# Finer hand-off of softmax probabilities to the transposes, and reordering of the attention tails against the recurrence set-up and the convolution variance

A Trainium2 kernel in raw Bass, reviewed for correctness before it was run.

## The reference

~~~python
import jax, jax.numpy as jnp
from jax import lax
import numpy as np
import math
D_MODEL = 1024
BATCH = 1
SEQ = 256
DEPTH = 2
ATTN_HEADS = 8
ATTN_HEAD_DIM = 64
ATTN_WIDTH = ATTN_HEADS * ATTN_HEAD_DIM
IDX_HEADS = 4
IDX_HEAD_DIM = 64
MAX_TOPK = 256
Q_BLOCK = 128
HGRN_HEADS = 4
HGRN_KEY_DIM = 128
HGRN_VAL_DIM = 128
HGRN_F_WIDTH = HGRN_HEADS * HGRN_KEY_DIM
HGRN_WIDTH = HGRN_HEADS * HGRN_VAL_DIM
HGRN_CHUNK = 64
D_FF = -(-8 * D_MODEL // (3 * 256)) * 256
ROPE_THETA = 10000.0
EPS = 1e-6
IN_WIDTHS = (ATTN_WIDTH, ATTN_WIDTH, ATTN_WIDTH,
             IDX_HEADS * IDX_HEAD_DIM, IDX_HEAD_DIM, IDX_HEADS,
             HGRN_F_WIDTH, HGRN_F_WIDTH, HGRN_WIDTH, HGRN_WIDTH,
             D_MODEL, D_MODEL)
D_IN = sum(IN_WIDTHS)
def rmsnorm(x, g):
    xf = x.astype(jnp.float32)
    xf = xf * lax.rsqrt(jnp.mean(xf * xf, axis=-1, keepdims=True) + EPS)
    return xf.astype(x.dtype) * g
def rope_tables(positions, dim):
    inv = ROPE_THETA ** (-jnp.arange(0, dim, 2, dtype=jnp.float32) / dim)
    ang = positions.astype(jnp.float32)[..., None] * inv
    return jnp.cos(ang)[:, :, None, :], jnp.sin(ang)[:, :, None, :]
def apply_rope(x, cos, sin):
    half = x.shape[-1] // 2
    x1 = x[..., :half].astype(jnp.float32)
    x2 = x[..., half:].astype(jnp.float32)
    return jnp.concatenate([x1 * cos - x2 * sin, x2 * cos + x1 * sin], axis=-1).astype(x.dtype)
def dsa_attention(q, k, v, qi, ki, wi):
    B, T, H, Dh = q.shape
    topk = min(MAX_TOPK, T // 4)
    nb = T // Q_BLOCK
    scale = Dh ** -0.5
    key_pos = jnp.arange(T)
    ki32 = ki.astype(jnp.float32)
    gather = jax.vmap(lambda a, i: a[i])
    def to_blocks(a):
        return a.reshape((B, nb, Q_BLOCK) + a.shape[2:]).swapaxes(0, 1)
    def block_fn(args):
        qb, qib, wib, start = args
        qpos = start + jnp.arange(Q_BLOCK)
        visible = key_pos[None, :] <= qpos[:, None]
        rel = jax.nn.relu(jnp.einsum('bqhd,bsd->bqhs', qib.astype(jnp.float32), ki32))
        score = jnp.einsum('bqh,bqhs->bqs', wib.astype(jnp.float32), rel)
        score = jnp.where(visible[None], score, -jnp.inf)
        _, idx = lax.top_k(score, topk)
        k_sel = gather(k, idx).astype(jnp.float32)
        v_sel = gather(v, idx).astype(jnp.float32)
        logits = jnp.einsum('bqhd,bqkhd->bhqk', qb.astype(jnp.float32), k_sel) * scale
        valid = idx <= qpos[None, :, None]
        logits = jnp.where(valid[:, None], logits, -jnp.inf)
        p = jax.nn.softmax(logits, axis=-1)
        return jnp.einsum('bhqk,bqkhd->bqhd', p, v_sel).astype(q.dtype)
    starts = jnp.arange(nb) * Q_BLOCK
    out = lax.map(block_fn, (to_blocks(q), to_blocks(qi), to_blocks(wi), starts))
    return out.swapaxes(0, 1).reshape(B, T, H * Dh)
def hgrn2_chunked(q, k, v, log_f):
    B, T, H, dk = q.shape
    dv = v.shape[-1]
    C = HGRN_CHUNK
    nc = T // C
    def chunks(a):
        return a.reshape(B, nc, C, H, a.shape[-1]).transpose(1, 0, 3, 2, 4)
    b = jnp.cumsum(chunks(log_f), axis=3)
    causal = jnp.tril(jnp.ones((C, C), dtype=bool))
    def step(S, xs):
        qc, kc, vc, bc = xs
        inter = jnp.einsum('bhtd,bhde->bhte', qc * jnp.exp(bc), S)
        diff = bc[:, :, :, None, :] - bc[:, :, None, :, :]
        decay = jnp.exp(jnp.where(causal[:, :, None], diff, -jnp.inf))
        A = jnp.einsum('bhtd,bhsd,bhtsd->bhts', qc, kc, decay)
        intra = jnp.einsum('bhts,bhse->bhte', A, vc)
        b_last = bc[:, :, -1:, :]
        S = jnp.exp(b_last[:, :, 0, :])[..., None] * S + jnp.einsum(
            'bhsd,bhse->bhde', kc * jnp.exp(b_last - bc), vc)
        return S, inter + intra
    S0 = jnp.zeros((B, H, dk, dv), jnp.float32)
    _, o = lax.scan(step, S0, (chunks(q), chunks(k), chunks(v), b))
    return o.transpose(1, 0, 3, 2, 4).reshape(B, T, H, dv)
def first_inputs(seed: int = 0) -> dict:
    key = jax.random.key(seed)
    ks = jax.random.split(key, 16)
    f32 = jnp.float32
    x = jax.random.normal(ks[0], (BATCH, SEQ, D_MODEL), f32)
    offset = jax.random.randint(ks[1], (BATCH, 1), 0, 4096, dtype=jnp.int32)
    positions = offset + jnp.arange(SEQ, dtype=jnp.int32)[None, :]
    res_scale = (2 * DEPTH) ** -0.5
    w_in = jax.random.normal(ks[2], (DEPTH, D_MODEL, D_IN), f32) * D_MODEL ** -0.5
    w_proj_attn = jax.random.normal(ks[3], (DEPTH, ATTN_WIDTH, D_MODEL), f32) * ATTN_WIDTH ** -0.5
    w_proj_hgrn = jax.random.normal(ks[4], (DEPTH, HGRN_WIDTH, D_MODEL), f32) * HGRN_WIDTH ** -0.5
    w_out = jax.random.normal(ks[5], (DEPTH, D_MODEL, D_MODEL), f32) * D_MODEL ** -0.5 * res_scale
    norm_mix = 1.0 + 0.02 * jax.random.normal(ks[6], (DEPTH, D_MODEL), f32)
    norm_ffn = 1.0 + 0.02 * jax.random.normal(ks[7], (DEPTH, D_MODEL), f32)
    q_norm = 1.0 + 0.02 * jax.random.normal(ks[8], (DEPTH, ATTN_HEAD_DIM), f32)
    k_norm = 1.0 + 0.02 * jax.random.normal(ks[9], (DEPTH, ATTN_HEAD_DIM), f32)
    hgrn_norm = 1.0 + 0.02 * jax.random.normal(ks[10], (DEPTH, HGRN_VAL_DIM), f32)
    hgrn_lower_bound = 0.5 * jax.random.normal(ks[11], (DEPTH, HGRN_F_WIDTH), f32)
    w_ffn_in = jax.random.normal(ks[12], (DEPTH, D_MODEL, 2 * D_FF), f32) * D_MODEL ** -0.5
    w_ffn_out = jax.random.normal(ks[13], (DEPTH, D_FF, D_MODEL), f32) * D_FF ** -0.5 * res_scale
    return {"x": x, "positions": positions, "w_in": w_in, "w_proj_attn": w_proj_attn,
            "w_proj_hgrn": w_proj_hgrn, "w_out": w_out, "norm_mix": norm_mix, "norm_ffn": norm_ffn,
            "q_norm": q_norm, "k_norm": k_norm, "hgrn_norm": hgrn_norm,
            "hgrn_lower_bound": hgrn_lower_bound, "w_ffn_in": w_ffn_in, "w_ffn_out": w_ffn_out}
def first_block(x, positions, w_in, w_proj_attn, w_proj_hgrn, w_out, norm_mix, norm_ffn,
              q_norm, k_norm, hgrn_norm, hgrn_lower_bound, w_ffn_in, w_ffn_out):
    B, T, _ = x.shape
    cos, sin = rope_tables(positions, ATTN_HEAD_DIM)
    split_points = list(np.cumsum(IN_WIDTHS)[:-1])
    lb_all = jnp.cumsum(jax.nn.softmax(hgrn_lower_bound.astype(jnp.float32), axis=0), axis=0)
    lb_all = lb_all - lb_all[:1]
    for l in range(DEPTH):
        h = rmsnorm(x, norm_mix[l])
        proj = h @ w_in[l]
        aq, ak, av, iq, ik, iw, hq, hf, hi, hg, ga, gb = jnp.split(proj, split_points, axis=-1)
        aq = apply_rope(rmsnorm(aq.reshape(B, T, ATTN_HEADS, ATTN_HEAD_DIM), q_norm[l]), cos, sin)
        ak = apply_rope(rmsnorm(ak.reshape(B, T, ATTN_HEADS, ATTN_HEAD_DIM), k_norm[l]), cos, sin)
        av = av.reshape(B, T, ATTN_HEADS, ATTN_HEAD_DIM)
        iq = apply_rope(iq.reshape(B, T, IDX_HEADS, IDX_HEAD_DIM), cos, sin) * (IDX_HEAD_DIM ** -0.5)
        ik = apply_rope(ik[:, :, None, :], cos, sin)[:, :, 0, :]
        iw = iw * (IDX_HEADS ** -0.5)
        y_attn = dsa_attention(aq, ak, av, iq, ik, iw)
        lb = lb_all[l].reshape(HGRN_HEADS, HGRN_KEY_DIM)
        hf32 = hf.astype(jnp.float32).reshape(B, T, HGRN_HEADS, HGRN_KEY_DIM)
        log_f = jnp.logaddexp(jnp.log(lb), jnp.log1p(-lb) + jax.nn.log_sigmoid(hf32))
        k_in = -jnp.expm1(log_f)
        q_h = jax.nn.silu(hq.astype(jnp.float32)).reshape(B, T, HGRN_HEADS, HGRN_KEY_DIM)
        v_h = hi.astype(jnp.float32).reshape(B, T, HGRN_HEADS, HGRN_VAL_DIM)
        o = hgrn2_chunked(q_h, k_in, v_h, log_f).astype(x.dtype)
        o = rmsnorm(o, hgrn_norm[l]) * jax.nn.silu(hg.reshape(B, T, HGRN_HEADS, HGRN_VAL_DIM))
        y_hgrn = o.reshape(B, T, HGRN_WIDTH)
        merged = jax.nn.sigmoid(ga) * (y_attn @ w_proj_attn[l]) + jax.nn.sigmoid(gb) * (y_hgrn @ w_proj_hgrn[l])
        x = x + merged @ w_out[l]
        h = rmsnorm(x, norm_ffn[l])
        g, u = jnp.split(h @ w_ffn_in[l], 2, axis=-1)
        x = x + (jax.nn.silu(g) * u) @ w_ffn_out[l]
    return x
DEPTH_2 = 1
D_MIX = D_MODEL
ATTN_WIDTH_2 = D_MIX // 2
HEAD_DIM = 64
N_HEADS = ATTN_WIDTH_2 // HEAD_DIM
CONV_WIDTH = D_MIX - ATTN_WIDTH_2
CONV_GROUPS = CONV_WIDTH // HEAD_DIM
CONV_K = 31
D_IN_2 = 3 * ATTN_WIDTH_2 + N_HEADS + 2 * CONV_WIDTH
D_FF_2 = int(math.ceil((8 * D_MODEL / 3) / 256) * 256)
N_MOD = 6
def rms_norm(x, g):
    xf = x.astype(jnp.float32)
    y = xf * lax.rsqrt(jnp.mean(xf * xf, axis=-1, keepdims=True) + EPS)
    return (y * g.astype(jnp.float32)).astype(x.dtype)
def layer_norm(x, g, b):
    xf = x.astype(jnp.float32)
    mu = jnp.mean(xf, axis=-1, keepdims=True)
    var = jnp.mean(jnp.square(xf - mu), axis=-1, keepdims=True)
    y = (xf - mu) * lax.rsqrt(var + EPS)
    return (y * g.astype(jnp.float32) + b.astype(jnp.float32)).astype(x.dtype)
def fox_attention(q, k, v, log_f):
    B, S, H, Dh = q.shape
    nb = S // Q_BLOCK
    scale = Dh ** -0.5
    cum = jnp.cumsum(log_f, axis=1)
    cum_k = jnp.transpose(cum, (0, 2, 1))[:, :, None, :]
    q_blocks = jnp.transpose(q.reshape(B, nb, Q_BLOCK, H, Dh), (1, 0, 2, 3, 4))
    c_blocks = jnp.transpose(cum.reshape(B, nb, Q_BLOCK, H), (1, 0, 3, 2))
    k_pos = jnp.arange(S, dtype=jnp.int32)
    def one_block(args):
        i, q_blk, c_blk = args
        s = jnp.einsum('bqhd,bkhd->bhqk', q_blk, k).astype(jnp.float32) * scale
        s = s + c_blk[..., None] - cum_k
        q_pos = i * Q_BLOCK + jnp.arange(Q_BLOCK, dtype=jnp.int32)
        mask = k_pos[None, :] <= q_pos[:, None]
        s = jnp.where(mask[None, None], s, -jnp.inf)
        p = jax.nn.softmax(s, axis=-1)
        return jnp.einsum('bhqk,bkhd->bqhd', p.astype(v.dtype), v)
    outs = lax.map(one_block, (jnp.arange(nb, dtype=jnp.int32), q_blocks, c_blocks))
    return jnp.transpose(outs, (1, 0, 2, 3, 4)).reshape(B, S, H * Dh)
def causal_depthwise_conv(u, w, b):
    C = u.shape[-1]
    out = lax.conv_general_dilated(
        u, w[:, None, :].astype(u.dtype), window_strides=(1,), padding=((CONV_K - 1, 0),),
        dimension_numbers=('NWC', 'WIO', 'NWC'), feature_group_count=C)
    return out + b.astype(u.dtype)
def hybrid_mixer(h, w_in, b_f, conv_w, conv_b, conv_ln_g, conv_ln_b, w_o):
    B, S, _ = h.shape
    proj = h @ w_in
    splits = [ATTN_WIDTH_2, 2 * ATTN_WIDTH_2, 3 * ATTN_WIDTH_2, 3 * ATTN_WIDTH_2 + N_HEADS,
              3 * ATTN_WIDTH_2 + N_HEADS + CONV_WIDTH]
    q, k, v, f_logit, conv_val, conv_gate = jnp.split(proj, splits, axis=-1)
    q = q.reshape(B, S, N_HEADS, HEAD_DIM)
    k = k.reshape(B, S, N_HEADS, HEAD_DIM)
    v = v.reshape(B, S, N_HEADS, HEAD_DIM)
    log_f = jax.nn.log_sigmoid((f_logit + b_f).astype(jnp.float32))
    attn = fox_attention(q, k, v, log_f)
    u = conv_val * jax.nn.sigmoid(conv_gate)
    u = causal_depthwise_conv(u, conv_w, conv_b)
    u = jax.nn.silu(layer_norm(u, conv_ln_g, conv_ln_b))
    return jnp.concatenate([attn, u], axis=-1) @ w_o
def swiglu_ffn(h, w_ffn_in, w_ffn_out):
    g, u = jnp.split(h @ w_ffn_in, 2, axis=-1)
    return (jax.nn.silu(g) * u) @ w_ffn_out
def second_inputs(seed: int = 0) -> dict:
    key = jax.random.key(seed)
    ks = jax.random.split(key, 24)
    f32 = jnp.float32
    L, D = DEPTH_2, D_MODEL
    def nrm(k, shape, s):
        return jax.random.normal(k, shape, f32) * s
    x = jax.random.normal(ks[0], (BATCH, SEQ, D), f32)
    c = jax.random.normal(ks[1], (BATCH, D), f32)
    w_in = jnp.concatenate([
        nrm(ks[2], (L, D, 3 * ATTN_WIDTH_2), D ** -0.5),
        nrm(ks[3], (L, D, N_HEADS), 0.5 * D ** -0.5),
        nrm(ks[4], (L, D, 2 * CONV_WIDTH), D ** -0.5),
    ], axis=-1)
    b_f = 2.5 + 0.5 * jax.random.normal(ks[5], (L, N_HEADS), f32)
    conv_w = nrm(ks[6], (L, CONV_K, CONV_WIDTH), CONV_K ** -0.5)
    conv_b = nrm(ks[7], (L, CONV_WIDTH), 0.01)
    conv_ln_g = 1.0 + nrm(ks[8], (L, CONV_WIDTH), 0.05)
    conv_ln_b = nrm(ks[9], (L, CONV_WIDTH), 0.01)
    w_o = nrm(ks[10], (L, D_MIX, D), D_MIX ** -0.5)
    w_ffn_in = nrm(ks[11], (L, D, 2 * D_FF_2), D ** -0.5)
    w_ffn_out = nrm(ks[12], (L, D_FF_2, D), D_FF_2 ** -0.5)
    mix_pre_g = 1.0 + nrm(ks[13], (L, D), 0.05)
    mix_post_g = 1.0 + nrm(ks[14], (L, D), 0.05)
    ffn_pre_g = 1.0 + nrm(ks[15], (L, D), 0.05)
    ffn_post_g = 1.0 + nrm(ks[16], (L, D), 0.05)
    ada_w = nrm(ks[17], (L, D, N_MOD * D), 0.5 * D ** -0.5)
    ada_b = nrm(ks[18], (L, N_MOD * D), 0.01)
    return {"x": x, "c": c, "w_in": w_in, "b_f": b_f, "conv_w": conv_w, "conv_b": conv_b,
            "conv_ln_g": conv_ln_g, "conv_ln_b": conv_ln_b, "w_o": w_o,
            "w_ffn_in": w_ffn_in, "w_ffn_out": w_ffn_out,
            "mix_pre_g": mix_pre_g, "mix_post_g": mix_post_g,
            "ffn_pre_g": ffn_pre_g, "ffn_post_g": ffn_post_g,
            "ada_w": ada_w, "ada_b": ada_b}
def second_block(x, c, w_in, b_f, conv_w, conv_b, conv_ln_g, conv_ln_b, w_o,
              w_ffn_in, w_ffn_out, mix_pre_g, mix_post_g, ffn_pre_g, ffn_post_g,
              ada_w, ada_b):
    c_act = jax.nn.silu(c)
    for i in range(DEPTH_2):
        mod = c_act @ ada_w[i] + ada_b[i]
        sh1, sc1, g1, sh2, sc2, g2 = [m[:, None, :] for m in jnp.split(mod, N_MOD, axis=-1)]
        h = rms_norm(x, mix_pre_g[i]) * (1.0 + sc1) + sh1
        y = hybrid_mixer(h, w_in[i], b_f[i], conv_w[i], conv_b[i], conv_ln_g[i], conv_ln_b[i], w_o[i])
        x = x + g1 * rms_norm(y, mix_post_g[i])
        h = rms_norm(x, ffn_pre_g[i]) * (1.0 + sc2) + sh2
        y = swiglu_ffn(h, w_ffn_in[i], w_ffn_out[i])
        x = x + g2 * rms_norm(y, ffn_post_g[i])
    return x
def setup_inputs(seed=0):
    out = dict(first_inputs(seed))
    for name, value in second_inputs(seed + 1).items():
        if name != "x":
            out[name + "_2"] = value
    return out
def reference(
    x, positions, w_in, w_proj_attn, w_proj_hgrn, w_out, norm_mix, norm_ffn, q_norm, k_norm,
    hgrn_norm, hgrn_lower_bound, w_ffn_in, w_ffn_out, c_2, w_in_2, b_f_2, conv_w_2, conv_b_2,
    conv_ln_g_2, conv_ln_b_2, w_o_2, w_ffn_in_2, w_ffn_out_2, mix_pre_g_2, mix_post_g_2,
    ffn_pre_g_2, ffn_post_g_2, ada_w_2, ada_b_2,
):
    x = first_block(
        x, positions, w_in, w_proj_attn, w_proj_hgrn, w_out, norm_mix, norm_ffn, q_norm, k_norm,
        hgrn_norm, hgrn_lower_bound, w_ffn_in, w_ffn_out,
    )
    return second_block(
        x, c_2, w_in_2, b_f_2, conv_w_2, conv_b_2, conv_ln_g_2, conv_ln_b_2, w_o_2, w_ffn_in_2,
        w_ffn_out_2, mix_pre_g_2, mix_post_g_2, ffn_pre_g_2, ffn_post_g_2, ada_w_2, ada_b_2,
    )
_drawn_inputs = setup_inputs
def setup_inputs(seed=0):
    import zlib
    import numpy as np
    out = dict(_drawn_inputs(seed))
    spreads = {}
    factors = {'norm_mix': 4.07,
     'norm_ffn': 4.4,
     'q_norm': 8.0,
     'k_norm': 8.0,
     'hgrn_norm': 8.0,
     'hgrn_lower_bound': 6.234,
     'conv_b_2': 64.0,
     'conv_ln_g_2': 37.312,
     'conv_ln_b_2': 200.0,
     'mix_pre_g_2': 13.019,
     'mix_post_g_2': 34.224,
     'ffn_pre_g_2': 27.312,
     'ffn_post_g_2': 36.6,
     'ada_b_2': 4.0}
    for name, (base, spread) in spreads.items():
        noise = np.random.default_rng([zlib.crc32(name.encode()), seed]).standard_normal(out[name].shape)
        drawn = base * np.exp(spread * noise) if base else spread * noise
        out[name] = __import__('jax').numpy.asarray(drawn.astype(out[name].dtype))
    for name, factor in factors.items():
        out[name] = (out[name] * factor).astype(out[name].dtype)
    return out
~~~

## The kernel before

This version passed the check below.

Parts that the change does not touch are left out, as marked.

~~~python
import math
from contextlib import ExitStack
import numpy as np
import concourse.bass as bass
from concourse import mybir
F32 = mybir.dt.float32
F32R = mybir.dt.float32r
I32 = mybir.dt.int32
U8 = mybir.dt.uint8
ALU = mybir.AluOpType
ACT = mybir.ActivationFunctionType
AX = mybir.AxisListType.X
P = 128
D = 1024
T = 256
NT = T // P
KC = D // P
DH = 64
H = 8
IH = 4
TOPK = 64
RH = 4
CH = 64
FF = 2816
FS = FF // 256
CONV_K = 31
SCALE = DH ** -0.5
EPS = 1e-6
NEG = -1e30
TAKEN = -3e38
LEVELS = (1, 2, 4, 8, 16, 32, 64)
LEVEL_BANK = (2, 3, 1, 2, 3, 0, 1, 2)
RAW = 6
SPL = 3
UC = 256
COLS = {}
# ... lines 37 to 40 left out
NPAR = sum(n for _, n in COLS.values())
CCOLS = {"ident": (0, 128), "vis": (128, 256), "inv": (384, 32), "eps": (416, 1)}
NCON = 417
W_AQ, W_AK, W_AV, W_IQ, W_IK, W_HQ, W_HF, W_HI, W_HG, W_GA, W_GB = (
    0, 512, 1024, 1536, 1792, 1860, 2372, 2884, 3396, 3908, 4932)
IKW = DH + IH
V_Q, V_K, V_V, V_F, V_VAL, V_GATE = 0, 512, 1024, 1536, 1544, 2056
PADW = T + CONV_K - 1
# ... lines 49 to 77 left out
UNITS = plan_units()
U0 = {b: min(n for n, u in enumerate(UNITS) if u[1] == b) for b in range(3)}
UOUT = {b: min(n for n, u in enumerate(UNITS) if u[0] in ("out", "tout") and u[1] == b) for b in range(3)}
UFF = {b: min(n for n, u in enumerate(UNITS) if u[:2] == ("gate", b)) for b in range(3)}
ADA_LAYER = 12
ADA_STEP = (1, 2, 3, 3, 4, 5, 5, 6, 6, 7, 8, 8)
ADA_STEPS = sorted(set(ADA_STEP))
ADA_GROUPS = [[j for j in range(ADA_LAYER) if ADA_STEP[j] == i] for i in ADA_STEPS]
ADA_AFTER = {UFF[b] + n: ADA_LAYER * b + j for b in range(2)
# ... lines 87 to 89 left out
LANDED = []
# ... lines 91 to 96 left out
NTH_NORM = {1: 0, 3: 1, 4: 2, 5: 3}
# ... lines 98 to 134 left out
BANKS, MOD_FREE = plan_banks()
def build(nc, a, out):
# ... lines 137 to 184 left out
    AT = at("AT", [P, RH, 3, P], F32, 167)
# ... lines 186 to 260 left out
    S = [nc.alloc_psum_tensor(f"stream{i}", [P, 512], F32)[:] for i in range(4)]
    A = [nc.alloc_psum_tensor(f"steps{i}", [P, 512], F32)[:] for i in range(4)]
# ... lines 263 to 275 left out
            self.last = (self.sem, self.count)
            return self.sem, 1
        def mark(self, event):
            event.seen += 1
            self.last = (event.sem, event.seen)
            return event.sem, 1
    landed = [sem(f"raw_landed{i}") for i in range(RAW)]
    ada_landed = [sem(f"ada_landed{i}") for i in range(2)]
    split_hi, split_lo, unit_done = sem("split_hi"), sem("split_lo"), sem("unit_done")
    def lo_at(m):
        return split_lo, m + 1
    ada_summed, ada_done = sem("ada_summed"), sem("ada_done")
    evac = {"act": sem("evac_by_act"), "dve": sem("evac_by_dve")}
    x_in = [sem(f"x_in{j}") for j in range(4)]
    gains_in, par_in, masks_in, out_done = sem("gains_in"), sem("params_in"), sem("masks_in"), sem("out_done")
    ones_set, cact_set = Event("ones_set"), Event("cact_set")
    rope_arg, rope_trig, lb_exp, lb_set, lb_max = (Event(n) for n in ("rope_arg", "rope_trig", "lb_exp", "lb_set", "lb_max"))
    n_sq, n_ms, n_rs, n_hn, n_hi, n_lo = (Event(n, k) for n, k in (
        ("norm_squares", 4), ("norm_sum", 1), ("norm_rstd", 1), ("norm_out", 4), ("norm_hi", 4), ("norm_lo", 4)))
    n_fold, p_fold = Event("norm_squares_folded", 4), Event("post_squares_folded", 4)
    p_sq, p_ms, p_rs = Event("post_squares", 4), Event("post_sum"), Event("post_rstd")
    x_hi, x_lo, n_rt, rt_set = Event("x_gained_hi", 4), Event("x_gained_lo", 4), Event("rstd_turned"), Event("rstd_of_token_set")
    sg_silu, d_part = Event("gate_silu_set", 2), Event("down_part", 3)
    x_new = Event("x_updated", 4)
    y_copied = Event("y2_copied", 4)
    x2_new = Event("x2_updated", 4)
    g_diag, g_row, g_set = Event("gain_diagonals_set"), Event("gain_rows", 2), Event("gain_rows_set", 2)
    x_turned, x_set, o_sq2, o_rs2 = Event("x_turned", 4), Event("x_tm_set", 4), Event("out_squares", 4), Event("out_rstd", 2)
    x_scaled, x_sq2, x_ms2 = Event("x_tm_scaled_by_act", 2), Event("x_tm_squares"), Event("x_tm_mean_squares")
    p_part, x_rs, x_norm, h_turned = Event("out_part", 3), Event("x_tm_rstd"), Event("x_tm_normed_set", 2), Event("h_turned", 4)
    ada_hi, ada_lo = sem("ada_hi"), sem("ada_lo")
    ada_read = Event("modulation_read", len(ADA_GROUPS))
    evac["mod"] = ada_read.sem
    gains_set, ones_rounded = Event("gains_set"), Event("ones_rounded")
    sh_hi, sh_lo, v_sig, g_silu = (Event(n) for n in ("shift_hi", "shift_lo", "value_gate_set", "shifted_silu_set"))
    i_rot, i_t, iT_set = Event("index_rotated", 2), Event("index_transposed", 2), Event("index_T_set", 2)
    s_mm, s_relu, s_used, s_sel = (Event(n, k) for n, k in (
        ("score_products", 2), ("score_relu", 2), ("relu_used", 2), ("selected", 2)))
    qk_sq, qk_ss, qk_rs, qk_rot, qk_t, qkT_set = (Event(n, k) for n, k in (
        ("qk_squares", 2), ("qk_sums", 2), ("qk_rstd", 2), ("qk_rotated", 2), ("qk_transposed", 4), ("qkT_set", 4)))
    a_lg, a_mx, a_ex, a_pt, a_pte, a_pv, a_y, a_yt, a_hi, a_lo = (Event(n, k) for n, k in (
        ("logits", 8), ("row_max_set", 2), ("probs_set", 2), ("probs_transposed", 6), ("probsT_set", 6),
        ("attended", 2), ("y_scaled", 2), ("y_transposed", 2), ("ya_hi_set", 2), ("ya_lo_set", 2)))
    r_k, r_m, r_lv, r_o, r_sq, r_var, r_rs, r_y, r_hi, r_lo, r_free, r_copy = (
        Event(n, k) for n, k in (
            ("keys_set", 1), ("decayed", 8),
            ("pair_products", 10), ("recurrence_out", 2), ("o_squares", 2), ("o_sum", 2), ("o_rstd", 2),
            ("yh_set", 1), ("yh_hi_set", 1), ("yh_lo_set", 1), ("pairs_taken", 5), ("blocks_copied", 3)))
    k_long, k_pack = Event("keys_decayed", 6), Event("keys_packed", 7)
    flip_set = Event("reversed_ident_set")
    r_back, r_back_set = Event("values_turned_back"), Event("values_reversed")
    r_diag, m_half = Event("diagonals_taken", 2), Event("merge_half", 2)
    g_sig, g_scaled = Event("gates_set", 2), Event("gates_scaled", 3)
    f_act, q_act, hg_act = Event("forget_set", 2), Event("hgrn_q_set", 2), Event("hgrn_gate_set", 2)
    g_mix, g_hi, g_lo = Event("mixed", 4), Event("mixed_hi", 4), Event("mixed_lo", 4)
    y_pv, y_y, y_yt, y_hi, y_lo = (Event("second_" + n, 2) for n in ("attended", "y_scaled", "y_transposed", "ya_hi_set", "ya_lo_set"))
    f_gu, f_hi, f_lo = Event("gu_set", FS), Event("gu_hi_set", FS), Event("gu_lo_set", FS)
    evac["gu"] = f_gu.sem
    c_diag, c_tap, c_pe = Event("diagonals_set", 4), Event("last_chunk_summed"), Event("last_chunk_set")
    c_fold2 = Event("conv_squares_folded")
    c_rows, v_set = Event("cum_rows_set"), Event("values_set")
    c_f, c_cum, c_fold, c_ms, c_mu, c_cen, c_sq, c_var, c_rs, c_aff, c_act, c_hi, c_lo = (
        Event(n, k) for n, k in (
            ("f_parts", 1), ("cum_set", 1), ("conv_folded", 1), ("conv_sum", 1), ("conv_mean", 1),
            ("conv_centred", 1), ("conv_squares", 1), ("conv_var", 1), ("conv_rstd", 1), ("conv_affine", 4),
            ("conv_silu", 4), ("conv_hi_set", 4), ("conv_lo_set", 4)))
    def name_of(m):
        return UNITS[m][2]
    def unit(b, name):
        return next(m for m, u in enumerate(UNITS) if u[1] == b and u[2] == name and u[0] in ("tm", "tw", "fm"))
    def ncols(m):
        return {"down": UC, "merge": UC, "tout": UC}.get(UNITS[m][0], UNITS[m][4])
    def held(m):
        return 2048 if UNITS[m][0] in ("down", "merge", "tout") else (4 if UNITS[m][0] == "tw" else KC) * ncols(m)
    def bank(m, i=0):
        return S[BANKS[m][0][i]]
    def evacuated(m):
        return evac[evac_engine(UNITS[m])], BANKS[m][2]
    HEAD_ORDER = (0, 2, 1, 3, 4, 6, 5, 7)
    conv_bank = bank(UOUT[2] + 3)
    turn_bank = [bank(UOUT[2] + j) for j in range(3)]
    y_bank = [A[1], turn_bank[0]]
    row_bank = [turn_bank[1:3], [turn_bank[2], conv_bank]]
# ... lines 359 to 423 left out
    def _(pe):
# ... lines 425 to 562 left out
        def norm_sum(ni):
            for j in range(4):
                pe.wait_ge(*n_fold.at(ni, j))
                mm = pe.matmul(A[0][:, 0:T], ones, hn[:, 2 * j, :], start=j == 0, stop=j == 3)
            mm.then_inc(n_ms.sem, 1)
        def square_sum(ni, j):
            pe.wait_ge(*n_sq.at(ni, j))
            for k in (2 * j, 2 * j + 1):
                mm = pe.matmul(A[0][:, 0:T], ones, hn[:, k, :], start=k == 0, stop=k == KC - 1)
            if j == 3:
                mm.then_inc(n_ms.sem, 1)
        def normed(ni, pairs=range(4)):
            return {2 * j: [n_lo.at(NTH_NORM[ni], j)] for j in pairs}
        def gained(ni, pairs=range(4)):
            return {2 * j: [x_lo.at(ni, j)] for j in pairs}
        def transposes(dst_banks, src, ev, chunks):
            for c in range(chunks):
                for t in range(NT):
                    mm = pe.transpose(dst_banks[c // 2][:, T * (c % 2) + P * t:T * (c % 2) + P * t + P],
                                      src[:, t, P * c:P * c + P], ident)
                if c % 2 == 1 or chunks == 1:
                    mm.then_inc(ev.sem, 1)
        def attend(b, qt, free):
            n_s = P * (qt + 1)
            qs = slice(P * qt, P * qt + P)
            B = A
            for x in free:
                pe.wait_ge(*x)
            for n, h in enumerate(HEAD_ORDER):
                if (b, qt, n) == (2, 1, 4):
                    yield
                    pe.wait_ge(*a_lo.at(2, 0))
                o = DH * (h % 2)
                dst = logit_bank(B, h)[:, 0:n_s]
                if b == 2:
                    mm = pe.matmul(dst, qa[0:DH + H, h, qs], ka[0:DH + H, h, 0:n_s], start=True, stop=True)
                else:
                    mm = pe.matmul(dst, qT[o:o + DH, h // 2, qs], kT[o:o + DH, h // 2, 0:n_s], start=True, stop=True)
                if n % 2:
                    mm.then_inc(a_lg.sem, 1)
            yield
            pe.wait_ge(*a_ex.at(b, qt))
            n_t = 0
            for h in range(H):
                for s in range(qt + 1):
                    mm = pe.transpose(B[n_t // 4][:, P * (n_t % 4):P * (n_t % 4) + P], pr[:, h, P * s:P * s + P], ident)
                    n_t += 1
                    if n_t % 4 == 0:
                        mm.then_inc(a_pt.sem, 1)
            yield
            if (b, qt) == (2, 1):
                for half in range(2):
                    for h in range(4 * half, 4 * half + 4):
                        if h % 2 == 0:
                            pe.wait_ge(*a_pte.at(b, 2 + h // 2))
                        for s in range(2):
                            mm = pe.matmul(B[2 * half][:, DH * (h - 4 * half):DH * (h - 4 * half) + DH], prT[:, h, s, :],
                                           v[:, s, DH * h:DH * h + DH], start=s == 0, stop=s == 1)
                    mm.then_inc(y_pv.sem, 1)
                for half in range(2):
                    yield
                    if half:
                        for e, n in BANKS[UOUT[2]][1]:
                            pe.wait_ge(evac[e], n)
                    pe.wait_ge(*y_y.at(0, half))
                    for c in range(2):
                        mm = pe.transpose(y_bank[half][:, P * c:P * c + P],
                                          ytm[:, 1, 256 * half + P * c:256 * half + P * c + P], ident)
                    mm.then_inc(y_yt.sem, 1)
                yield
                return
            pv = B[2] if qt == 0 else B[0]
            for h in range(H):
                if h % (4 // (qt + 1)) == 0:
                    pe.wait_ge(*a_pte.at(b, (0, 2)[qt] + h // (4 // (qt + 1))))
                for s in range(qt + 1):
                    mm = pe.matmul(pv[:, DH * h:DH * h + DH], prT[:, h, s, :], v[:, s, DH * h:DH * h + DH],
                                   start=s == 0, stop=s == qt)
            mm.then_inc(a_pv.sem, 1)
            yield
            pe.wait_ge(*a_y.at(b, qt))
            dst = B[3] if qt == 0 else B[1]
            for c in range(4):
                mm = pe.transpose(dst[:, P * c:P * c + P], ytm[:, qt, P * c:P * c + P], ident)
            mm.then_inc(a_yt.sem, 1)
            yield
# ... lines 649 to 847 left out
            stream(1, {2 * j: [g_lo.at(b, j)] for j in range(4)})
            stream(3)
            feed_forward(b)
        pe.wait_ge(*ones_set.at(0))
        mixer(0)
        mixer(1)
        pe.wait_ge(*sh_lo.at(0))
        stream(1, gained(4))
        norm_sum(4)
        stream(1)
        pe.wait_ge(*n_rs.at(4))
        turn_x(0)
        turn_x(1)
        stream(1, normed(4))
        turn_x(2)
        turn_x(3)
        stream(6)
        pe.wait_ge(*c_rows.at(0))
        pe.wait_ge(*x_set.upto(0))
        first = attend(2, 0, [evacuated(unit(2, "k1"))])
        second = attend(2, 1, [a_pte.at(2, 1)])
        taps = last_chunk()
        next(first)
        stream(1)
        next(first)
        stream(1)
        next(second)
        pe.wait_ge(*evacuated(unit(2, "v1")))
        next(first)
        next(taps)
        next(first)
        next(taps)
        next(second)
        next(taps)
        next(taps)
        next(second)
        pe.wait_ge(*c_fold.at(0))
        mm = pe.matmul(conv_bank[:, T:2 * T], ones, hn2[:, 0, :], start=True, stop=True)
        mm.then_inc(c_ms.sem, 1)
        next(second)
        next(second)
        pe.wait_ge(*c_fold2.at(0))
        mm = pe.matmul(conv_bank[:, 0:T], ones, scr[:, 0, :], start=True, stop=True)
        mm.then_inc(c_var.sem, 1)
        next(second)
        stream(2)
        gain_rows(0)
        stream(2)
        gain_rows(1)
        feed_forward(2)
    @block.scalar
    def _(act):
        lane = Lane("act_lane")
        cur = [0]
        act.dma_start(par, a["params"]).then_inc(gains_in, 16)
        load_x(act, 0)
        load_x(act, 2)
        act.preload_act_table_set("natural_log_exp_and_others")
        def f(out_, in_, func, **kw):
            return act.activation(out_, in_, func, **kw)
        def split(m):
            if m >= len(UNITS):
                return
            act.wait_ge(landed[m % RAW], LANDED[m])
            if m >= SPL:
                act.wait_ge(unit_done, m - SPL + 1)
            n = held(m)
            f(wh[m % SPL][:, 0:n], raw[m % RAW][:, 0:n], ACT.Copy).then_inc(split_hi, 1)
        def step():
            cur[0] += 1
        def split_ahead():
            split(cur[0] - 1 + SPL)
        def tick(n=1):
            for _ in range(n):
                step()
                split_ahead()
        def here():
            return cur[0] - 1
        def emptied():
            lane.last = (evac["act"], BANKS[here()][2])
            return evac["act"], 1
        def unit_in(m=None):
            act.wait_ge(unit_done, (here() if m is None else m) + 1)
        def b2(m):
            return bank(m).rearrange("p (c t) -> p c t", c=2)
        def rstd(dst, src, n, ev_in, ev_out, load=True):
            if load:
# ... lines 935 to 991 left out
            out_squares(0, p_part.at(0, 0))
            out_squares(1, p_part.at(0, 1))
            out_factor(0)
            out_squares(2, p_part.at(0, 2))
            x_squares(0)
            out_squares(3, (unit_done, UOUT[2] + 4))
            out_factor(1)
            for j in range(1, 4):
                x_squares(j)
            act.wait_ge(*x_ms2.at(0))
            f(rs_x, rest_x, ACT.Ln, scale=1.0 / D, bias=eps).then_inc(*lane.step())
            act.wait_ge(*lane.last)
            f(rs_x, rs_x, ACT.Exp, scale=-0.5).then_inc(*lane.mark(x_rs))
            act.wait_ge(*lane.last)
            for j in (2, 3):
                f(xn[:, j, :], x_tm[:, j, :], ACT.Copy, scale=rs_x[:, 1:2]).then_inc(*lane.mark(x_scaled))
            for j in range(4):
                if j == 2:
                    act.wait_ge(*h_turned.at(0, 2))
                    for k in (4, 5):
                        f(hn2[:, k, :], A[2][:, T * (k % 2):T * (k % 2) + T], ACT.Identity, scale=gain[:, 1, k:k + 1],
                          bias=mod[:, 3, k:k + 1]).then_inc(*lane.step())
                    act.wait_ge(*lane.last)
                else:
                    act.wait_ge(*n_hn.at(NTH_NORM[5], j if j < 2 else 2))
                f(hh[:, 2 * j:2 * j + 2, :], hn2[:, 2 * j:2 * j + 2, :], ACT.Copy).then_inc(*lane.mark(n_hi))
            rows_in(1)
        def final_out():
            act.preload_act_table_set("natural_log_exp_and_others")
            for j in range(4):
                out_squares(j, d_part.at(2, j) if j < 3 else (unit_done, len(UNITS)))
                if j % 2:
                    out_factor(j // 2)
        def attend(b, qt):
            n_s = P * (qt + 1)
            B = A
            act.wait_ge(*a_mx.at(b, qt))
            for h in range(H):
                scale = qsc[:, H * qt + h:H * qt + h + 1] if b < 2 else SCALE
                ins = f(pr[:, h, 0:n_s], pr[:, h, 0:n_s], ACT.Exp, scale=scale, bias=mx[:, qt, h:h + 1],
                        accum_out=den[:, qt, h:h + 1])
                if h == H - 1:
                    ins.then_inc(*lane.mark(a_ex))
                else:
                    ins.then_inc(*lane.step())
            yield
            n_b = 2 * (qt + 1)
            for i in range(n_b):
                act.wait_ge(*a_pt.at(b, (0, 2)[qt] + i))
                if qt == 0:
                    dst = prT[:, 4 * i:4 * i + 4, 0, :]
                else:
                    dst = prT[:, 2 * i:2 * i + 2, :, :].rearrange("p h s q -> p (h s) q")
                f(dst, B[i].rearrange("p (n q) -> p n q", n=4), ACT.Copy).then_inc(*lane.mark(a_pte))
            yield
            if (b, qt) == (2, 1):
                for half in range(2):
                    act.wait_ge(*y_yt.at(0, half))
                    f(ya_h[:, 2 * half:2 * half + 2, P:2 * P], y_bank[half][:, 0:256].rearrange("p (c q) -> p c q", c=2), ACT.Copy)\
                        .then_inc(*lane.mark(y_hi))
                yield
                return
            act.wait_ge(*a_yt.at(b, qt))
            src = (B[3] if qt == 0 else B[1]).rearrange("p (c q) -> p c q", c=4)
            f(ya_h[:, :, P * qt:P * qt + P], src, ACT.Copy).then_inc(*lane.mark(a_hi))
            yield
        def feed_forward(b):
            if b < 2:
                f(ones_r, ones, ACT.Copy).then_inc(*lane.mark(ones_rounded))
            for i in range(FS):
                tick()
                if scaled_after(UNITS[here()]):
                    if i == 0:
                        rstd(rs, A[0][:, 0:T], D, n_ms.at(2 * b + 1), n_rs)
                    act.wait_ge(*evacuated(here()))
                    f(sg[i % 2], sg[i % 2], ACT.Silu).then_inc(*lane.mark(sg_silu))
                    if i == 0:
                        normed_hi(2 * b + 1)
                else:
                    unit_in()
                    if i >= 2:
                        act.wait_ge(*f_gu.at(b, i - 2))
                    f(sg[i % 2], bank(here()), ACT.Silu).then_inc(*emptied())
# ... lines 1075 to 1381 left out
    def _(dve):
# ... lines 1383 to 1515 left out
                w = iwh[:, qt, h:h + 1]
                if h == 0:
                    ts_(sc, rel[:, h, 0:n_s], w, None, ALU.mult).then_inc(*lane.step())
                else:
                    dve.wait_ge(*lane.last)
                    ins = stt(sc, rel[:, h, 0:n_s], w, sc, ALU.mult, ALU.add)
                    ins.then_inc(*lane.mark(s_used)) if h == IH - 1 else ins.then_inc(*lane.step())
            dve.wait_ge(*lane.last)
            stt(sc, seen, -NEG, sc, ALU.add, ALU.add).then_inc(*lane.step())
            chosen = lane.last
            for r in range(TOPK // 8):
                dve.wait_ge(*chosen)
                dve.max(top8, sc).then_inc(*lane.step())
                dve.wait_ge(*lane.last)
                dve.match_replace(sc, top8, sc, TAKEN).then_inc(*lane.step())
                chosen = lane.last
                if r == 3:
                    yield
            dve.wait_ge(*lane.last)
            ts_(sel[:, qt, 0:n_s], sc, TAKEN, None, ALU.is_equal).then_inc(*lane.step())
            dve.wait_ge(*lane.last)
            stt(sel[:, qt, 0:n_s], sel[:, qt, 0:n_s], -NEG, seen, ALU.mult, ALU.add).then_inc(*lane.mark(s_sel))
            yield
        def attend(b, qt, bias):
            n_s = P * (qt + 1)
            B = A
            if qt:
                dve.wait_ge(*a_pt.at(b, 1))
            for n, h in enumerate(HEAD_ORDER):
                if (b, qt, n) == (2, 1, 4):
                    yield
                if n % 2 == 0:
                    dve.wait_ge(*a_lg.at(b, 4 * qt + n // 2))
                dve.tensor_tensor_reduce(pr[:, h, 0:n_s], logit_bank(B, h)[:, 0:n_s], bias,
                                            1.0, TAKEN, ALU.add, ALU.max, mx[:, qt, h:h + 1]).then_inc(*lane.step())
            dve.wait_ge(*lane.last)
            if b < 2:
                stt(mx[:, qt, :], mx[:, qt, :], -1.0, qsc[:, H * qt:H * qt + H], ALU.mult, ALU.mult).then_inc(*lane.mark(a_mx))
            else:
                ts_(mx[:, qt, :], mx[:, qt, :], -SCALE, None, ALU.mult).then_inc(*lane.mark(a_mx))
            yield
            dve.wait_ge(*a_ex.at(b, qt))
            dve.reciprocal(den[:, qt, :], den[:, qt, :]).then_inc(*lane.step())
            dve.wait_ge(*lane.last)
            if (b, qt) != (2, 1):
                dve.wait_ge(*a_pv.at(b, qt))
            if (b, qt) == (2, 1):
                for half in range(2):
                    dve.wait_ge(*y_pv.at(0, half))
                    hs = slice(4 * half, 4 * half + 4)
                    tt(ytm[:, 1, 256 * half:256 * half + 256].rearrange("p (h d) -> p h d", h=4),
                       B[2 * half][:, 0:256].rearrange("p (h d) -> p h d", h=4),
                       den[:, 1, hs].unsqueeze(2).broadcast_to([P, 4, DH]), ALU.mult).then_inc(*lane.mark(y_y))
                    yield
                for half in range(2):
                    dve.wait_ge(*y_hi.at(0, half))
                    tt(ya_l[:, 2 * half:2 * half + 2, P:2 * P], y_bank[half][:, 0:256].rearrange("p (c q) -> p c q", c=2),
                       ya_h[:, 2 * half:2 * half + 2, P:2 * P].bitcast(F32), ALU.subtract).then_inc(*lane.mark(y_lo))
                yield
                return
            pv = B[2] if qt == 0 else B[0]
            tt(ytm[:, qt, :].rearrange("p (h d) -> p h d", h=H), pv.rearrange("p (h d) -> p h d", h=H),
                      den[:, qt, :].unsqueeze(2).broadcast_to([P, H, DH]), ALU.mult).then_inc(*lane.mark(a_y))
            yield
            dve.wait_ge(*a_hi.at(b, qt))
            src = (B[3] if qt == 0 else B[1]).rearrange("p (c q) -> p c q", c=4)
            qs = slice(P * qt, P * qt + P)
            tt(ya_l[:, :, qs], src, ya_h[:, :, qs].bitcast(F32), ALU.subtract).then_inc(*lane.mark(a_lo))
            yield
        def halves(ap, h):
            v_ = ap.rearrange("p c (n two h) -> p c n two h", two=2, h=h)
            return v_[:, :, :, 0, :], v_[:, :, :, 1, :]
        def longer_blocks(i):
            first, second = halves(blk[i], 1)
            tt(blk[i + 1].unsqueeze(3), first, second, ALU.mult).then_inc(*lane.step())
        def longer_decay(b, i):
            h = 2 ** i
            n = P // (2 * h)
            first = halves(blk[i], 1)[0]
            ahead = blk[i][:, :, 0:P >> i][:, :, 1::2]
            behind = blk[i][:, :, P >> i:T >> i][:, :, 1::2][:, :, ::-1]
            q2 = halves(qp, h)[1]
            k1, k2 = halves(hk[:, 0], h)[0], halves(hk[:, 1], h)[1]
# ... lines 1599 to 1663 left out
        def mixer(b):
# ... lines 1665 to 1703 left out
            tick()
            next(chosen[1])
            tick()
            first, second = attend(b, 0, sel[:, 0, 0:P]), attend(b, 1, sel[:, 1, :])
            dve.wait_ge(*s_sel.at(b, 0))
            def scaled_tick(dst, by=rs):
                step()
                scaled_evac(dst, by)
                split_ahead()
            step()
            scaled_evac(scr[:, 0:2, :])
            step()
            scaled_evac(scr[:, 2:4, :])
            next(first)
            split_ahead((1,))
            next(chosen[1])
            split_ahead()
            scaled_tick(hq[:, 0:2, :])
            dve.wait_ge(*f_act.at(b, 1))
            if b == 0:
                dve.wait_ge(*lb_set.at(0))
            for c in range(RH):
                ts_(scr[:, c, :], scr[:, c, :], oml[:, b, c:c + 1], lbs[:, b, c:c + 1], ALU.mult, ALU.add).then_inc(*lane.step())
            wide = oml[:, b, :].unsqueeze(2).broadcast_to([P, RH, P])
            tt(hk[:, 0], hkn[:, :, 0:P], wide, ALU.mult).then_inc(*lane.step())
            tt(hk[:, 1], hkn[:, :, P:T][:, :, ::-1], wide, ALU.mult).then_inc(*lane.mark(r_k))
            dve.tensor_copy(rs_kept, rs).then_inc(*lane.step())
            scaled_tick(hq[:, 2:4, :])
            next(first)
            scaled_tick(hg[:, 0:2, :])
            next(first)
            dve.wait_ge(*s_sel.at(b, 1))
            step()
            scaled_evac(hg[:, 2:4, :])
            next(second)
            split_ahead()
            scaled_tick(ga[:, 0:2, :])
            scaled_tick(ga[:, 2:4, :])
            next(second)
            tick()
            dve.wait_ge(*q_act.at(b, 1))
            for g in range(2):
                gs = slice(2 * g, 2 * g + 2)
                tt(qp[:, gs, :], hq[:, gs, :], scr[:, gs, :], ALU.mult).then_inc(*(lane.mark(r_m) if g else lane.step()))
            longer_blocks(0)
            tt(flip, ident[:, ::-1], ones, ALU.mult).then_inc(*lane.mark(flip_set))
            next(second)
            tick()
            for t in range(NT):
                dve.wait_ge(*r_lv.at(b, t))
                tt(AT[:, :, t, :], A[t].rearrange("p (c q) -> p c q", c=RH),
                   (flip if t else ident).unsqueeze(1).broadcast_to([P, RH, P]), ALU.mult).then_inc(*lane.mark(r_diag))
            for i in range(7):
                dve.wait_ge(*lane.last)
                longer_decay(b, i)
                if i < 6:
                    longer_blocks(i + 1)
                if i < 5:
                    take(b, i)
                if i % 2:
                    tick()
            wide_rs = rs_kept.unsqueeze(1).broadcast_to([P, 4, T])
            dve.wait_ge(*evacuated(unit(b, "ga3")))
            tt(ga[:, 4:8, :], ga[:, 4:8, :], wide_rs, ALU.mult).then_inc(*lane.mark(g_scaled))
            tick()
            dve.wait_ge(*evacuated(unit(b, "gb1")))
            tt(gb[:, 0:4, :], gb[:, 0:4, :], wide_rs, ALU.mult).then_inc(*lane.mark(g_scaled))
            scaled_tick(gb[:, 4:6, :], rs_kept)
            for i in range(2):
                dve.wait_ge(*r_rs.at(b, i))
                for c in range(2 * i, 2 * i + 2):
                    stt(scr[:, c, :], A[2 + i][:, T * (c % 2):T * (c % 2) + T], pc("hgrn_norm", b),
                           rso[:, c, :], ALU.mult, ALU.mult).then_inc(*lane.step())
            dve.wait_ge(*lane.last)
            dve.wait_ge(*hg_act.at(b, 1))
            tt(scr, scr, hg, ALU.mult).then_inc(*lane.mark(r_y))
            dve.wait_ge(*r_hi.at(b))
            tt(yh_l, scr, yh_h.bitcast(F32), ALU.subtract).then_inc(*lane.mark(r_lo))
            step()
            dve.wait_ge(*evacuated(here()))
            tt(gb[:, 6:8, :], gb[:, 6:8, :], rs_kept.unsqueeze(1).broadcast_to([P, 2, T]), ALU.mult).then_inc(*lane.mark(g_scaled))
            split_ahead()
            dve.wait_ge(*g_sig.upto(b))
            def gate_a(j):
                tt(mixa[j % 2], bank(UOUT[b] - 4 + j, 0), ga[:, 2 * j:2 * j + 2, :].rearrange("p c t -> p (c t)"), ALU.mult)\
                    .then_inc(*lane.step())
            for j in range(2):
                dve.wait_ge(*m_half.at(b, j))
# ... lines 1792 to 1935 left out
                                      ALU.mult, ALU.add).then_inc(*(lane.mark(c_cum) if t else lane.step()))
            dve.wait_ge(*lane.last)
        conv(range(7, 10), (0, 1))
        tick()
        conv(range(10, 16), (0, 1))
        tick()
        unit_in()
        dve.wait_ge(*evacuated(here() - 1))
        tt(upad[:, 2:4, CONV_K - 1:PADW], bank(here()).rearrange("p (c t) -> p c t", c=2), sgate, ALU.mult)\
            .then_inc(*emptied())
        conv(range(16, 20), (0, 1))
        tick()
        conv(range(20, 24), (0, 1))
        tick()
        conv(range(24, 28), (0, 1))
        tick()
        first, second = (attend(2, qt, vis[:, T - P * (qt + 1):T]) for qt in range(NT))
        next(first)
        conv(range(28, CONV_K), (0, 1))
        conv(range(0, 18), (2,))
        next(second)
        next(first)
        conv(range(18, 22), (2,))
        next(first)
        conv(range(22, 26), (2,))
        next(second)
        conv(range(26, CONV_K), (2,))
        step()
        split_ahead()
        dve.wait_ge(*lane.last)
        tt(hn2[:, 0, :], cv[:, 0, :], cv[:, 1, :], ALU.add).then_inc(*lane.step())
        dve.wait_ge(*lane.last)
        tt(hn2[:, 0, :], hn2[:, 0, :], cv[:, 2, :], ALU.add).then_inc(*lane.step())
        dve.wait_ge(*lane.last)
        dve.wait_ge(*c_pe.at(0))
        tt(hn2[:, 0, :], hn2[:, 0, :], cv[:, 3, :], ALU.add).then_inc(*lane.mark(c_fold))
        step()
        split_ahead()
        step()
        dve.wait_ge(*c_mu.at(0))
        tt(cv, cv, rs.unsqueeze(1).broadcast_to([P, 4, T]), ALU.subtract).then_inc(*lane.mark(c_cen))
        next(second)
        dve.wait_ge(*c_sq.at(0))
        tt(scr[:, 0:2, :], scr[:, 0:2, :], scr[:, 2:4, :], ALU.add).then_inc(*lane.step())
        dve.wait_ge(*lane.last)
        tt(scr[:, 0, :], scr[:, 0, :], scr[:, 1, :], ALU.add).then_inc(*lane.mark(c_fold2))
        next(second)
        next(second)
        split_ahead()
        dve.wait_ge(*c_rs.at(0))
        for c in range(4):
            stt(cv[:, c, :], cv[:, c, :], pc("ln_g", c), rs, ALU.mult, ALU.mult).then_inc(*lane.mark(c_aff))
        for c in range(4):
            dve.wait_ge(*c_hi.at(0, c))
            tt(yc_l[:, c, :], cv[:, c, :], yc_h[:, c, :].bitcast(F32), ALU.subtract).then_inc(*lane.mark(c_lo))
        def gained_out(i, j):
            dve.wait_ge(*g_set.at(i, j % 2))
            dve.wait_ge(*o_sq2.at(i, j))
            tt(yg[:, j, :], A[j], gain_row[i][:, j % 2, :], ALU.mult).then_inc(*lane.step())
            return lane.last
        def finished(i, j, gained):
            dve.wait_ge(*o_rs2.at(i, j // 2))
            dve.wait_ge(*gained)
            stt(x_tm[:, j, :], yg[:, j, :], rs_t[:, j // 2:j // 2 + 1], x_tm[:, j, :], ALU.mult, ALU.add)\
                .then_inc(*lane.mark(x2_new))
        tick(2)
        step()
        dve.wait_ge(*x_set.upto(0))
        parts = [gained_out(0, 0), gained_out(0, 1)]
        for j in range(2):
            finished(0, j, parts[j])
        parts += [gained_out(0, 2), gained_out(0, 3)]
        for j in range(2, 4):
            finished(0, j, parts[j])
        dve.wait_ge(*x_sq2.at(0))
        tt(rest_x, sum_x[:, 0:4:2], sum_x[:, 1:4:2], ALU.add).then_inc(*lane.mark(x_ms2))
        dve.wait_ge(*x_rs.at(0))
        for j in range(2):
            ts_(xn[:, j, :], x_tm[:, j, :], rs_x[:, 0:1], None, ALU.mult).then_inc(*lane.mark(x_norm))
        def affine(j):
            dve.wait_ge(*h_turned.at(0, j))
            for k in (2 * j, 2 * j + 1):
                ins = ts_(hn2[:, k, :], A[j][:, T * (k % 2):T * (k % 2) + T], gain[:, 1, k:k + 1], mod[:, 3, k:k + 1],
                          ALU.mult, ALU.add)
                ins.then_inc(*(lane.mark(n_hn) if k % 2 else lane.step()))
        def low(j):
            dve.wait_ge(*n_hi.at(NTH_NORM[5], j))
            tt(hl[:, 2 * j:2 * j + 2, :], hn2[:, 2 * j:2 * j + 2, :], hh[:, 2 * j:2 * j + 2, :].bitcast(F32), ALU.subtract)\
                .then_inc(*lane.mark(n_lo))
# ... lines 2025 to 2064 left out
_WEIGHTS = ["w_in", "w_proj_attn", "w_proj_hgrn", "w_out", "w_ffn_in", "w_ffn_out", "w_in_2", "w_o_2",
            "w_ffn_in_2", "w_ffn_out_2", "ada_w_2"]
def kernel(**inputs):
# ... lines 2068 to 2083 left out
    aps = {k: nc.dram_tensor("in_" + k, x.shape, mybir.dt.from_np(x.dtype), kind="ExternalInput").ap()
           for k, x in arrays.items()}
    out = nc.dram_tensor("out", (T, D), F32, kind="ExternalOutput").ap()
# ... lines 2087 to 2090 left out
~~~

## The change

The probabilities of each query tile are announced per pair of heads instead of once, so the tensor engine can start transposing the first heads while the scalar engine still computes the exponentials of the rest. In the first block's mixer, the low half of the attention output is taken before the recurrence's decayed queries are formed, which frees its PSUM bank sooner. In the second block, the attention output is finished before the convolution variance is summed, so the first output-projection unit can run while the variance is still being prepared.

~~~diff
--- before.py
+++ after.py
@@ -313,9 +313,9 @@
         ("score_products", 2), ("score_relu", 2), ("relu_used", 2), ("selected", 2)))
     qk_sq, qk_ss, qk_rs, qk_rot, qk_t, qkT_set = (Event(n, k) for n, k in (
         ("qk_squares", 2), ("qk_sums", 2), ("qk_rstd", 2), ("qk_rotated", 2), ("qk_transposed", 4), ("qkT_set", 4)))
     a_lg, a_mx, a_ex, a_pt, a_pte, a_pv, a_y, a_yt, a_hi, a_lo = (Event(n, k) for n, k in (
-        ("logits", 8), ("row_max_set", 2), ("probs_set", 2), ("probs_transposed", 6), ("probsT_set", 6),
+        ("logits", 8), ("row_max_set", 2), ("probs_set", 8), ("probs_transposed", 6), ("probsT_set", 6),
         ("attended", 2), ("y_scaled", 2), ("y_transposed", 2), ("ya_hi_set", 2), ("ya_lo_set", 2)))
     r_k, r_m, r_lv, r_o, r_sq, r_var, r_rs, r_y, r_hi, r_lo, r_free, r_copy = (
         Event(n, k) for n, k in (
             ("keys_set", 1), ("decayed", 8),
@@ -600,11 +600,12 @@
                     mm = pe.matmul(dst, qT[o:o + DH, h // 2, qs], kT[o:o + DH, h // 2, 0:n_s], start=True, stop=True)
                 if n % 2:
                     mm.then_inc(a_lg.sem, 1)
             yield
-            pe.wait_ge(*a_ex.at(b, qt))
             n_t = 0
             for h in range(H):
+                if h % 2 == 0:
+                    pe.wait_ge(*a_ex.at(b, 4 * qt + h // 2))
                 for s in range(qt + 1):
                     mm = pe.transpose(B[n_t // 4][:, P * (n_t % 4):P * (n_t % 4) + P], pr[:, h, P * s:P * s + P], ident)
                     n_t += 1
                     if n_t % 4 == 0:
@@ -885,13 +886,14 @@
         mm = pe.matmul(conv_bank[:, T:2 * T], ones, hn2[:, 0, :], start=True, stop=True)
         mm.then_inc(c_ms.sem, 1)
         next(second)
         next(second)
+        next(second)
+        stream(1)
         pe.wait_ge(*c_fold2.at(0))
         mm = pe.matmul(conv_bank[:, 0:T], ones, scr[:, 0, :], start=True, stop=True)
         mm.then_inc(c_var.sem, 1)
-        next(second)
-        stream(2)
+        stream(1)
         gain_rows(0)
         stream(2)
         gain_rows(1)
         feed_forward(2)
@@ -1029,9 +1031,9 @@
             for h in range(H):
                 scale = qsc[:, H * qt + h:H * qt + h + 1] if b < 2 else SCALE
                 ins = f(pr[:, h, 0:n_s], pr[:, h, 0:n_s], ACT.Exp, scale=scale, bias=mx[:, qt, h:h + 1],
                         accum_out=den[:, qt, h:h + 1])
-                if h == H - 1:
+                if h % 2:
                     ins.then_inc(*lane.mark(a_ex))
                 else:
                     ins.then_inc(*lane.step())
             yield
@@ -1553,9 +1555,9 @@
                 stt(mx[:, qt, :], mx[:, qt, :], -1.0, qsc[:, H * qt:H * qt + H], ALU.mult, ALU.mult).then_inc(*lane.mark(a_mx))
             else:
                 ts_(mx[:, qt, :], mx[:, qt, :], -SCALE, None, ALU.mult).then_inc(*lane.mark(a_mx))
             yield
-            dve.wait_ge(*a_ex.at(b, qt))
+            dve.wait_ge(*a_ex.at(b, 4 * qt + 3))
             dve.reciprocal(den[:, qt, :], den[:, qt, :]).then_inc(*lane.step())
             dve.wait_ge(*lane.last)
             if (b, qt) != (2, 1):
                 dve.wait_ge(*a_pv.at(b, qt))
@@ -1741,14 +1743,14 @@
             scaled_tick(ga[:, 2:4, :])
             next(second)
             tick()
             dve.wait_ge(*q_act.at(b, 1))
+            next(second)
             for g in range(2):
                 gs = slice(2 * g, 2 * g + 2)
                 tt(qp[:, gs, :], hq[:, gs, :], scr[:, gs, :], ALU.mult).then_inc(*(lane.mark(r_m) if g else lane.step()))
             longer_blocks(0)
             tt(flip, ident[:, ::-1], ones, ALU.mult).then_inc(*lane.mark(flip_set))
-            next(second)
             tick()
             for t in range(NT):
                 dve.wait_ge(*r_lv.at(b, t))
                 tt(AT[:, :, t, :], A[t].rearrange("p (c q) -> p c q", c=RH),
@@ -1973,15 +1975,14 @@
         split_ahead()
         step()
         dve.wait_ge(*c_mu.at(0))
         tt(cv, cv, rs.unsqueeze(1).broadcast_to([P, 4, T]), ALU.subtract).then_inc(*lane.mark(c_cen))
-        next(second)
+        for _ in range(3):
+            next(second)
         dve.wait_ge(*c_sq.at(0))
         tt(scr[:, 0:2, :], scr[:, 0:2, :], scr[:, 2:4, :], ALU.add).then_inc(*lane.step())
         dve.wait_ge(*lane.last)
         tt(scr[:, 0, :], scr[:, 0, :], scr[:, 1, :], ALU.add).then_inc(*lane.mark(c_fold2))
-        next(second)
-        next(second)
         split_ahead()
         dve.wait_ge(*c_rs.at(0))
         for c in range(4):
             stt(cv[:, c, :], cv[:, c, :], pc("ln_g", c), rs, ALU.mult, ALU.mult).then_inc(*lane.mark(c_aff))
~~~

## The check

The check is the build for the chip, then a run in the instruction-level simulator with its race detector on. The run must end, and the outputs must be finite and agree with the reference within bounds. The ways it can end:

A. it passes
B. a data race: two accesses to the same memory (SBUF, PSUM or DRAM) that nothing orders, a PSUM bank conflict among them
C. a semaphore race: a wait that different increments can meet, or an increment or clear that is not ordered with a wait and can change what the wait sees
D. deadlock or hang: instructions wait on each other for ever, whether the build finds the cycle, the simulator stops, or the run times out
E. NaN or inf turns up in an output or on the way
F. wrong values: finite, but they differ from the reference by more than the check allows
G. a read of memory that was never written or still holds another tile's data, or an access out of bounds
H. the build refuses the kernel: no space, an operand or instruction that the hardware rules do not allow, or a check of the builder such as low-precision accumulation
I. the chip stops the program with an error

## The review, before the run

**`a_ex` counts.** `Event("probs_set", 8)` gives eight increments per layer. ScalarE marks on `if h % 2`, four per query tile, and tile 0 precedes tile 1. PE waits for `a_ex.at(b, 4 * qt + h // 2)` at h = 0, 2, 4, 6, so each wait covers heads h and h+1. DVE waits for `4 * qt + 3`, the last mark, before it inverts `den`. The counts agree. A consumer of `a_ex` in the omitted lines with an old index would now wait too little, but none is visible.

**PSUM under the earlier transposes.** The transposes overwrite logit banks. Every exponential follows `act.wait_ge(*a_mx.at(b, qt))`, and `a_mx` follows DVE's read of all eight heads. Starting at the first mark is therefore safe. Writes to `pr` of later heads are disjoint from the heads being transposed.

**Second block, PE against DVE.** The generator steps still match. PE does `y_pv`, half 0 and half 1, then one unit, then waits for `c_fold2`. DVE does `y_y` 0, `y_y` 1 and both `y_lo`, then `c_sq` and `c_fold2`. The projection writes A[0..3] while the variance goes to `conv_bank`, so no bank is shared. The first output unit no longer waits for the variance.

The open point is ScalarE, whose tail is not shown. DVE now waits for `y_hi` before it produces `c_fold2`. If ScalarE waits for `c_var` before its `y_hi` copies, the three engines form a cycle. If `y_hi` comes first, it is fine, and the aim of the change suggests that order.

**First block, the moved `next(second)`.** This step waits for `a_hi` and marks `a_lo`. It frees A[1], which receives the diagonal products of t = 1. Those products appear to need only `hq`, `hk` and free banks. The eight `r_m` marks match the eight entries of `LEVEL_BANK`, so `qp` belongs to the levels.

`flip` deserves the least trust. DVE writes it with `tt(flip, ident[:, ::-1], ones, ALU.mult)`. DVE reads it in `tt(AT[:, :, t, :], ..., (flip if t else ident)...)` at t = 1. No DVE wait on `flip_set` or `lane.last` stands between the two; there are only `tick()` and the waits on `r_lv`.

Before the change the order came indirectly. `flip` was followed by the `a_lo` mark, PE had to see `a_lo` before refilling A[1], and `r_lv.at(b, 1)` came after that. Now `a_lo` precedes both `qp` and `flip`. PE can complete `r_lv` without any evidence that `flip` has landed. An `r_m` wait would not help, because that mark also precedes `flip`.

A PE wait on `flip_set` ahead of the diagonals would restore the order. `LEVEL_BANK` is (2, 3, 1, 2, 3, 0, 1, 2) and skips bank 0 where a plain cycle would use it. This suggests that the value reversal, the likely PE user of `flip`, takes A[0] after the diagonals have left it. Its `flip_set` wait would then come too late.

The Trainium skill's VectorE page ("VectorE: DVE Perf Modes") says that program order and the drain do not make a same-engine read-after-write safe. This kernel acts accordingly, for instance with `dve.wait_ge(*s_sel.at(b, 1))` on DVE's own mark. A detector that demands such waits would report `flip`.

**Other hazards of the move.** `longer_blocks(1)` reads `blk[1]` after a wait on the later `r_diag`, so it is covered. `qp` reads `scr` behind `q_act`. If PE waited for `flip_set` before the y transposes, the move would deadlock, which is less likely.

**Numerics and legality.** No formula, shape, dtype or address changes, and nothing new is read before it is written.

Chances: A 34%, B 47%, C 2%, D 14%, E 0.5%, F 1%, G 1%, H 0.5%, I 0%.

Forecast: B.

## The result

The version failed with a data race.

~~~text
RaceCondition: Single-core race (core 0)
READ(reversed_ident_78) without proper synchronization with prior op WRITE(reversed_ident_78) which is DVE instruction #199, but this READ is only synchronized with DVE instructions through #195.
Prior Instruction I-11373 : DVE TensorTensor out=[dt.float32@reversed_ident_78_set:[[128, 128], [1, 128]]] in=[dt.float32@consts_184_set+127:[[417, 128], [-1, 128]], dt.float32@ones_187_set:[[128, 128], [1, 128]]] op=AluOpType.mult  update:S[reversed_ident_set]++1
Current Instruction I-11380 : DVE TensorTensor wait:S[pair_products]>=2 out=[dt.float32@AT_109_set+128:[[1536, 128], [384, 4], [1, 128]]] in=[dt.float32@steps1_set:[[512, 128], [1, 512]], dt.float32@reversed_ident_78_set:[[128, 128], [0, 4], [1, 128]]] op=AluOpType.mult  update:S[diagonals_taken]++1
~~~

## The repair

A later version passed the same check. Against the failing version:

~~~diff
--- before.py
+++ after.py
@@ -1745,18 +1745,19 @@
             tick()
             dve.wait_ge(*q_act.at(b, 1))
             next(second)
             for g in range(2):
                 gs = slice(2 * g, 2 * g + 2)
                 tt(qp[:, gs, :], hq[:, gs, :], scr[:, gs, :], ALU.mult).then_inc(*(lane.mark(r_m) if g else lane.step()))
             longer_blocks(0)
             tt(flip, ident[:, ::-1], ones, ALU.mult).then_inc(*lane.mark(flip_set))
             tick()
+            dve.wait_ge(*flip_set.at(b))
             for t in range(NT):
                 dve.wait_ge(*r_lv.at(b, t))
                 tt(AT[:, :, t, :], A[t].rearrange("p (c q) -> p c q", c=RH),
                    (flip if t else ident).unsqueeze(1).broadcast_to([P, RH, P]), ALU.mult).then_inc(*lane.mark(r_diag))
             for i in range(7):
                 dve.wait_ge(*lane.last)
                 longer_decay(b, i)
                 if i < 6:
                     longer_blocks(i + 1)
~~~

## Why

The move of `next(second)` in the first block's mixer took away the only ordering between the write of `flip` and its read in the t = 1 product, both on VectorE.

**The two instructions.** The message names the write as `tt(flip, ident[:, ::-1], ones, ALU.mult)`. Its input steps backwards through the constants and its update is `reversed_ident_set`. The reader is the product into `AT`, with input `steps1` (`A[1]`) and output offset 128, which is t = 1 in `AT[:, :, t, :]`. Its wait is `pair_products` >= 2. `r_lv` is `("pair_products", 10)`, so value 2 fits `r_lv.at(b, 1)` in the first layer, b = 0.

**Counting to #195.** In the failing order VectorE issues:
- the `ya_l` subtraction, which marks `a_lo`;
- two `qp` products;
- one product in `longer_blocks(0)`;
- the write of `flip`.

With `flip` as #199, counting back makes `longer_blocks(0)` #198, the `qp` products #197 and #196, and the `ya_l` subtraction #195. The reader is synchronized "only ... through #195", exactly the instruction that marks `a_lo`. The link fits this chain: the subtraction reads `A[1]`, the tensor engine refills `A[1]` after `a_lo`, and VectorE then waits on `r_lv`. The tensor engine's own wait on `a_lo` is in lines left out; the number 195 supports it.

**Why the old order passed.** There the subtraction came after `flip`. The same chain through `a_lo` and `r_lv` then covered every earlier VectorE instruction, `flip` included. In the printed VectorE code no wait names `flip`'s own event; the position of the step gave the order. After the move, the chain ends four instructions short. The `r_m` mark on #197 could not have helped, since it too precedes #199.

**The repair.** It is one line, `dve.wait_ge(*flip_set.at(b))`, ahead of the loop over t. `flip` is marked once per layer on that event, and VectorE now waits for that increment before either diagonal product. This orders the read after the write's completion, so it cures the race and does not merely hide it. Of the two products in this loop, only the one at t = 1 needs it, because t = 0 reads `ident`. A wait inside the loop at t = 1 alone should also do (not run).

**What is unrelated.** The eight marks of `a_ex`, the waits at `4 * qt + h // 2` and `4 * qt + 3`, and the new order around `c_fold2` remain in the passing version. So does the moved `next(second)`. They were not faults under this check.

**Not settled.** The message reports one race, in the first layer. Whether the second layer's read would also have been reported is not shown. Where the tensor engine first waits on `flip_set`, if it does, is not shown either.

## On a chip

Harm on a chip is not shown. The Trainium skill's page "VectorE: DVE Perf Modes" reports stale reads between two consecutive VectorE instructions with no semaphore, but also that one intervening VectorE instruction removed them, and here the t = 0 product lies between the write and the read. The order was therefore unguaranteed, though in those measured terms probably harmless; nothing above ran on hardware.

## The review in hindsight

The forecast and the named place were both right. The deciding step was to ask what had ordered `flip` before the change: "`flip` was followed by the `a_lo` mark, PE had to see `a_lo` before refilling A[1], and `r_lv.at(b, 1)` came after that." Seeing that the move put `a_lo` ahead of `flip` gave the race, and the tool's #195 falls on the instruction that marks `a_lo`. The remark that an `r_m` wait would not help is also sound.

The argument from `LEVEL_BANK` about where the tensor engine waits on `flip_set` was a guess. The report shows that no such wait ordered this read; it does not confirm the guess about bank 0.

The use of the VectorE page was incomplete, though not wrong. The review cited the danger of a same-engine read-after-write but left out that one intervening VectorE instruction removed it in the measurements. The visible t = 0 product is such an instruction. This does not affect the forecast, which concerned the detector.

The review named two routes to deadlock: ScalarE's unseen order of `y_hi` and `c_var`, and a possible tensor-engine wait on `flip_set` ahead of the y transposes. The later version passed with both reorderings in place, which closes both.

## What to carry to other kernels

When a step that marks a semaphore is moved earlier in an engine's stream, list the instructions it jumps over and ask which of them relied on that mark to be known complete. A chain through other engines that starts at the mark of a compute instruction covers that instruction and the compute that stood before it on its engine, so a write that now follows the mark loses that cover even when write and read are on the same engine. Here the cure was a wait on the write's own event before the read, and that event already existed.
